# One hybrid layer: gated feed-forwards, state-space mixing, attention and gated projection

A Trainium2 kernel in Tile, and a series of changes to it. Each change is traced through the code, then its result is given.

The kernel runs one layer over two 128-row blocks held as residual tiles in SBUF, with weights streamed by DMA in quarters of up to four 128-row slices. Each fp32 operand of a weight product is split into a high and a low part, and TensorE sums three partial products into PSUM banks from the pools `acc` (four one-bank slots) and `aux` (two two-bank slots). Pairs of column blocks can go through `Seven`, which replaces eight block products by seven and combines the banks on VectorE and ScalarE. Deferred work is held in generators that `step()` advances between matmul groups. Slots come from tagged pools, semaphores are placed from the recorded tile accesses, and `pin` keeps chosen instructions in program order.

## The inputs

The reference program's inputs, by name, type and shape:

~~~text
x: float32 [1, 256, 2048]
p: float32 [1, 1, 256, 256]
ffn1_norm: float32 [1, 2048]
ffn1_w_gate: float32 [1, 2048, 5632]
ffn1_w_up: float32 [1, 2048, 5632]
ffn1_w_down: float32 [1, 5632, 2048]
mix_norm: float32 [1, 2048]
w_in: float32 [1, 2048, 4096]
ssm_lambda_re: float32 [1, 64, 64]
ssm_lambda_im: float32 [1, 64, 64]
ssm_b_re: float32 [1, 64, 64, 16]
ssm_b_im: float32 [1, 64, 64, 16]
ssm_c_re: float32 [1, 64, 16, 64]
ssm_c_im: float32 [1, 64, 16, 64]
ssm_log_dt: float32 [1, 64]
ssm_d: float32 [1, 1024]
ssm_w_glu: float32 [1, 1024, 1024]
ssm_b_glu: float32 [1, 1024]
q_norm: float32 [1, 128]
k_norm: float32 [1, 128]
out_norm_ssm: float32 [1, 1024]
out_norm_sb: float32 [1, 1024]
w_out: float32 [1, 2048, 2048]
ffn2_norm: float32 [1, 2048]
ffn2_w_gate: float32 [1, 2048, 5632]
ffn2_w_up: float32 [1, 2048, 5632]
ffn2_w_down: float32 [1, 5632, 2048]
ple_norm: float32 [1, 2048]
w_ple_gate: float32 [1, 2048, 2048]
w_ple_proj: float32 [1, 256, 2048]
ple_post_norm: float32 [1, 2048]
~~~

## The kernel

This version passes the check below. Parts that the changes do not touch are left out, as marked.

~~~python
import math
from contextlib import ExitStack, contextmanager
import concourse.bass as bass
import concourse.tile as tile
from concourse import mybir
from concourse._compat import with_exitstack
from concourse.masks import make_identity
F32 = mybir.dt.float32
F32R = mybir.dt.float32r
I32 = mybir.dt.int32
AF = mybir.ActivationFunctionType
ALU = mybir.AluOpType
AX = mybir.AxisListType
P = 128
EPS = 1e-6
LAMBDA_RE_MAX = -1e-4
MAGIC = 12582912.0
LOG2E = 1.4426950408889634
LN2_HI = 0.693359375
LN2_LO = -2.12194440e-4
PI2_HI = 6.28125
PI2_MID = 0.0019350051879882812
PI2_LO = 2.0 * math.pi - PI2_HI - PI2_MID
NB = 512
SL = 4
COLUMNS = ["ffn1_norm", "mix_norm", "ffn2_norm", "ple_norm", "out_norm_ssm", "out_norm_sb", "ssm_b_glu", "ssm_d",
           "q_norm", "k_norm"]
@with_exitstack
def layer_kernel(ctx: ExitStack, tc: tile.TileContext, a: dict, shapes: dict, out: bass.AP):
    nc = tc.nc
    _, T, D = shapes["x"]
    F = shapes["ffn1_w_gate"][2]
    SW = shapes["ssm_d"][1]
    NG, NP = shapes["ssm_lambda_re"][1:]
    HC = shapes["ssm_b_re"][3]
    DH = shapes["q_norm"][1]
    NH = (shapes["w_in"][2] - SW) // 3 // DH
    PD = shapes["p"][3]
    TT = T // P
    ND = D // NB
    KD = D // P
    NF = F // NB
    NR = NG // 2
    NC = T // SL
    assert TT == 2 and NP == 64 and HC == 16 and DH == P and NC == 64 and SW == NH * DH
    cpool = ctx.enter_context(tc.tile_pool(name="const", bufs=1))
    smp = ctx.enter_context(tc.tile_pool(name="small", bufs=9))
    wp = ctx.enter_context(tc.tile_pool(name="wts", bufs=4))
    actp = ctx.enter_context(tc.tile_pool(name="act", bufs=1))
    comp = ctx.enter_context(tc.tile_pool(name="com", bufs=1))
    dramp = ctx.enter_context(tc.tile_pool(name="scratch", bufs=1, space=bass.MemoryType.DRAM))
    accp = ctx.enter_context(tc.tile_pool(name="acc", bufs=4, space=bass.MemoryType.PSUM))
    auxp = ctx.enter_context(tc.tile_pool(name="aux", bufs=2, space=bass.MemoryType.PSUM))
    count = [0]
    def uid(s):
        count[0] += 1
        return f"{s}_{count[0]}"
    def get(pool, tag, width=1024, bufs=1):
        return pool.tile([P, width], F32, tag=tag, name=uid(tag), bufs=bufs)
    def com(tag):
        return get(comp, tag, *{"sg": (1024, 1), "h": (1024, 2), "sq": (NB, 1), "mid": (2048, 1)}[tag])
    def phase(name):
        return tc.tile_pool(name=name, bufs=1, reuse_waits="tile")
    def aux(s="aux"):
        return auxp.tile([P, 1024], F32, tag="aux", name=uid(s))
    def acc(s="acc"):
        return accp.tile([P, NB], F32, tag="acc", name=uid(s))
    def small(n=8):
        return smp.tile([P, 8], F32, tag="sm", name=uid("sm"))[:, :n]
    def halves(kind):
        return [
            actp.tile([P, 4, T], F32R, tag=kind + s, name=uid(kind + s), bufs={"n": 4, "h": 2}[kind])
# ... lines 73 to 75 left out
    def start(g):
        beside.append(g)
        return g
    def step():
        for g in list(beside):
            if next(g, beside) is beside:
                beside.remove(g)
    def finish(g):
        for _ in g:
            pass
    def put_off(steps, fn, *args):
        def g():
            for _ in range(steps):
                yield
            fn(*args)
        return start(g())
    def pin(ins):
        return tc.keep_in_program_order(ins)
    ident = cpool.tile([P, P], F32, name="ident")
    make_identity(nc, ident)
    ones = cpool.tile([P, P], F32, name="ones")
    nc.gpsimd.memset(ones, 1.0)
    late_r, ident_r, tri_r, all_r = (cpool.tile([P, P], F32R, name=s + "_r") for s in ("late", "ident", "tri", "all"))
# ... lines 99 to 106 left out
    def place_x():
        for t in range(TT):
            x = wp.tile([P, ND, NB], F32, tag="raw", name=uid("x"), bufs=5)
            xt[t][:] = [x[:, n, :] for n in range(ND)]
    def fetch_x(rows):
        place_x()
        for n in range(ND):
# ... lines 114 to 116 left out
    scr_x = dramp.tile([T, D], F32, name="scr_x")
    def load_x(n):
        for t in range(TT):
            nc.sync.dma_start(xt[t][n], a["x"][0, t * P : (t + 1) * P, n * NB : (n + 1) * NB])
# ... lines 121 to 127 left out
    NCOL = sum(widths)
    gains = cpool.tile([P, NCOL + T], F32, name="gains")
    nc.scalar.dma_start(gains, a["turned"][:, : NCOL + T])
    def col(name, k, n=1):
        c0 = sum(widths[: COLUMNS.index(name)])
        return gains[:, c0 + k : c0 + k + n]
    def split(hi, lo, src, scale=None, pinned=False):
        if scale is None:
            copy = nc.scalar.copy(hi, src)
# ... lines 137 to 140 left out
        else:
            split_each(hi.unsqueeze(1), lo.unsqueeze(1), src.unsqueeze(1), [scale])
    def split_each(hi, lo, src, scales):
        for j, scale in enumerate(scales):
            nc.scalar.activation(hi[:, j], src[:, j], AF.Copy, scale=scale)
        for j, scale in enumerate(scales):
# ... lines 147 to 149 left out
            )
    def rsqrt_mean(ss, n, width):
        ms = small(width)
        nc.vector.tensor_scalar(ms, ss, 1.0 / n, EPS, op0=ALU.mult, op1=ALU.add)
        r = small(width)
        nc.scalar.activation(r, ms, AF.Sqrt)
        nc.vector.reciprocal(r, r)
        t = small(width)
        nc.vector.tensor_tensor(out=t, in0=r, in1=r, op=ALU.mult)
        nc.vector.tensor_tensor(out=t, in0=t, in1=ms, op=ALU.mult)
        nc.vector.tensor_scalar(t, t, -0.5, 1.5, op0=ALU.mult, op1=ALU.add)
        nc.vector.tensor_tensor(out=r, in0=r, in1=t, op=ALU.mult)
        return r
    def turn_blocks(mid, src, t, k0, nk):
        nc.vector.transpose(
            mid[:, :, t, k0 : k0 + nk, :].rearrange("p q f b -> p f q b"),
            src.rearrange("p (f q b) -> p f q b", f=nk, q=4),
        )
    def turn_quarters(out, mid, steps):
        def g():
            for _ in range(steps):
                yield
            for i in range(4):
                for q in range(4):
                    nc.sync.dma_start(
                        out[32 * q : 32 * q + 32].rearrange("p (t i w) -> p t i w", t=TT, i=4)[:, :, i],
                        mid[32 * i : 32 * i + 32, q].rearrange("p t f b -> p t (f b)"),
                    )
                yield
        return start(g())
    def by_tile(out, nk):
        return out.rearrange("p (x f b) -> p f x b", f=nk, b=32)
    def in_32(u):
        return u.rearrange("p j (x b) -> p j x b", b=32)
    def warm_up(n):
        ps = aux()
        for _ in range(n):
            pin(nc.tensor.matmul(ps[:, :P], lhsT=ones, rhs=ones, start=True, stop=True))
    def first_quarters(w, xn):
        rest = com("h")
        raws = [wp.tile([P, 4, NB], F32, tag="raw", name=uid("raw"), bufs=5) for _ in range(2)]
        src = [w[i * NB : (i + 1) * NB, :NB].rearrange("(j p) n -> p j n", p=P) for i in range(2)]
        for j in range(2):
            nc.sync.dma_start(raws[0][:, j, :], src[0][:, j, :])
        nc.scalar.dma_start(rest[:, : 3 * T], a["turned"][:, NCOL + T : NCOL + 4 * T])
        nc.sync.dma_start(raws[0][:, 2:, :], src[0][:, 2:, :])
        second = xn.laid(1)
        for j in range(0, 4, 2):
            nc.sync.dma_start(raws[1][:, j : j + 2, :], src[1][:, j : j + 2, :])
        part = halves("n")
        parts = [[wp.tile([P, 2, NB], F32R, tag=s, name=uid(s)) for s in ("whi", "wlo")] for _ in range(2)]
        for j in range(4):
            xj = rest[:, (j - 1) * T : j * T] if j else gains[:, NCOL:]
            xhi, xlo = (u[:, j, :] for u in part)
            whi, wlo = (u[:, j % 2, :] for u in parts[j // 2])
            gain = col(xn.gain, j)
            if j:
                pin(nc.scalar.activation(xhi, xj, AF.Copy, scale=gain))
            else:
                pin(nc.vector.tensor_scalar(xhi, xj, gain, None, op0=ALU.mult))
            pin(nc.scalar.copy(whi, raws[0][:, j, :]))
            pin(nc.vector.scalar_tensor_tensor(
                out=xlo, in0=xj, scalar=gain, in1=xhi.bitcast(F32), op0=ALU.mult, op1=ALU.subtract
            ))
            pin(nc.vector.tensor_tensor(out=wlo, in0=raws[0][:, j, :], in1=whi.bitcast(F32), op=ALU.subtract))
        xn.parts[0] = part
        xn.parted(1, second.rearrange("p (j s) -> p j s", j=4))
        return [(h, *parts[h]) for h in range(2)], weight_split(raws[1], 4)
    ring = [None, 0]
    def weight_pair():
# ... lines 220 to 222 left out
        return [
            pool.tile([P, 2, NB], F32R, tag=s, name=uid(s), bufs=3 if pool is extra else None) for s in tags
        ]
    @contextmanager
    def sums_phase(name):
        with phase(name) as pool:
            yield pool
            ring[0] = None
    def weight_split(raw, nk, own=None):
        for h in range(nk // 2):
            if own:
                hi, lo = (own.tile([P, 2, NB], F32R, name=uid(s)) for s in ("whi", "wlo"))
            else:
                hi, lo = weight_pair()
            split(hi, lo, raw[:, 2 * h : 2 * h + 2, :])
            yield h, hi, lo
    def weight_halves(w, k0, nk, n0, own=None):
        raw = wp.tile([P, 4, NB], F32, tag="raw", name=uid("raw"), bufs=5)
        src = w[k0 * P : (k0 + nk) * P, n0 : n0 + NB].rearrange("(j p) n -> p j n", p=P)
        nc.sync.dma_start(raw[:, :nk, :], src)
        return weight_split(raw, nk, own)
    def gemm_half(ps, half, ts, start, stop, cols=slice(0, NB)):
        (ahi, alo), (h, hi, lo) = half
        for j in range(2):
            for t in ts:
                lh = ahi[:, 2 * h + j, t * P : (t + 1) * P]
                ll = alo[:, 2 * h + j, t * P : (t + 1) * P]
                nc.tensor.matmul(ps[t], lhsT=lh, rhs=hi[:, j, cols], start=start and j == 0, stop=False)
                nc.tensor.matmul(ps[t], lhsT=ll, rhs=hi[:, j, cols], start=False, stop=False)
        for j in range(2):
            for t in ts:
                lh = ahi[:, 2 * h + j, t * P : (t + 1) * P]
                nc.tensor.matmul(ps[t], lhsT=lh, rhs=lo[:, j, cols], start=False, stop=stop and j == 1)
    def gemm_block(act, w, n0, nkt, first=()):
        ps = [acc(), acc()]
        for k0 in range(0, nkt, 4):
            part = act(k0 // 4)
            quarter = first[k0 // 4] if k0 // 4 < len(first) else weight_halves(w, k0, min(4, nkt - k0), n0)
            for half in list(quarter):
                k = k0 + 2 * half[0]
                gemm_half(ps, (part, half), range(TT), k == 0, k + 2 == nkt)
                if first and half[0] == 0 and k0 + 4 < nkt:
                    act(k0 // 4 + 1)
                step()
        return ps
    def gemm_pair(act, ws, nkt):
        ps = [[acc(), acc()] for _ in ws]
        last = nkt // 4 - 1
        for ks in (range(last - 1), (last - 1,), (last,)):
            for (w, n0), banks in zip(ws, ps):
                for k in ks:
                    part = act(k)
                    for half in list(weight_halves(w, 4 * k, 4, n0)):
                        gemm_half(banks, (part, half), range(TT), k + half[0] == 0, k == last and half[0] == 1)
                        step()
                if last in ks:
                    yield banks
    def gemm_resident(act, w, n0, nkt, own, own_k, parts=1):
        halves = []
        for k0 in range(0, nkt, 4):
            part = act(k0 // 4)
            for half in weight_halves(w, k0, min(4, nkt - k0), n0, own=own if k0 < own_k else None):
                halves.append((part, half))
        for t in range(TT):
            n = parts if t == TT - 1 else 1
            for c in range(n):
                ps = acc()[:, : NB // n]
                for i, half in enumerate(halves):
                    gemm_half({t: ps}, half, (t,), i == 0, i == len(halves) - 1, slice(c * NB // n, (c + 1) * NB // n))
                yield ps
# ... lines 293 to 346 left out
        def rs(self, t):
            return self.r[:, t : t + 1]
    def whole_rows(pool, parts, pinned=False):
        hi, lo = parts
        u = pool.tile([P, 2, NB], F32, tag="sum", name=uid("whole"), bufs=2)
        added = nc.vector.tensor_tensor(
            out=u.rearrange("p j n -> p (j n)"), in0=hi.bitcast(F32).rearrange("p j t -> p (j t)"),
            in1=lo.bitcast(F32).rearrange("p j t -> p (j t)"), op=ALU.add,
        )
        if pinned:
            pin(added)
        return u.rearrange("p j n -> p (j n)").rearrange("p (j x b) -> p j x b", j=4, b=32)
    def sum_forms(pool, u, kind="n"):
        sums = pool.tile([P, 2, NB], F32, tag="sum", name=uid("rows"), bufs=2)
        s = sums.rearrange("p j n -> p (j n)").rearrange("p (z j x b) -> p z j x b", z=4, j=2, b=32)
        (a11, a21), (a12, a22) = ([u[:, k : k + 2, 4 * t : 4 * t + 4] for t in range(TT)] for k in (0, 2))
        for z, (x, y, op) in enumerate((
            (a21, a22, ALU.subtract), (s[:, 0], a11, ALU.subtract),
            (a11, a21, ALU.subtract), (a12, s[:, 1], ALU.add),
        )):
            nc.vector.tensor_tensor(out=s[:, z], in0=x, in1=y, op=op)
        both = halves(kind)
        split(*both, sums.rearrange("p j n -> p (j n)").rearrange("p (z t) -> p z t", z=4))
        return both
    class Seven:
        def __init__(self, act, sums, ws, pool, turns):
            self.act, self.sums, self.ws, self.pool, self.turns = act, sums, ws, pool, turns
            self.banks = {}
            self.begun = set()
        def bank(self, z):
            if z not in self.banks:
                if z in (1, 2, 4, 5):
                    self.banks[z] = acc()
                else:
                    double = aux()
                    for i, zz in enumerate((6, 7) if z in (6, 7) else (3, 8)):
                        self.banks[zz] = double[:, i * NB : (i + 1) * NB]
                    self.banks[6.7 if z in (6, 7) else 3.8] = double
            return self.banks[z]
        def begin(self, z):
            fresh = z not in self.begun
            self.begun.add(z)
            return fresh
        def product(self, z, left, src, final):
            self.multiply(z, left, self.prepare(src), final)
        def prepare(self, src):
            hi, lo = weight_pair()
            self.last = split(hi, lo, src)
            return hi, lo
        def multiply(self, z, left, parts, final):
            hi, lo = parts
            ps = self.bank(z)
            begin = self.begin(z)
            lh, ll = left
            for j in range(2):
                nc.tensor.matmul(ps, lhsT=lh[j], rhs=hi[:, j], start=begin and j == 0, stop=False)
                nc.tensor.matmul(ps, lhsT=ll[j], rhs=hi[:, j], start=False, stop=False)
            for j in range(2):
                nc.tensor.matmul(ps, lhsT=lh[j], rhs=lo[:, j], start=False, stop=z in final and j == 1)
        def add(self, x, y):
            t = self.pool.tile([P, 2, NB], F32, tag="sum", name=uid("sum"), bufs=2)
            nc.vector.tensor_tensor(out=t, in0=x, in1=y, op=ALU.add)
            return t
        def load(self, kb):
            raws = []
            for w, n0 in self.ws:
                raw = wp.tile([P, 4, NB], F32, tag="raw", name=uid("raw"), bufs=5)
                nc.sync.dma_start(
                    raw, w[4 * kb * P : 4 * (kb + 1) * P, n0 : n0 + NB].rearrange("(j p) n -> p j n", p=P)
                )
                raws.append(raw)
            return [raw[:, 2 * h : 2 * h + 2, :] for raw in raws for h in range(2)]
        def lefts(self, kb):
            parts, sums = self.act(kb), self.sums(kb)
            def whole(k, t):
                return [[u[:, 2 * k + j, t * P : (t + 1) * P] for j in range(2)] for u in parts]
            def summed(z):
                return [[u[:, z, j * P : (j + 1) * P] for j in range(2)] for u in sums]
            return whole, summed
        def single(self, kb, one, six, seven):
            b11, b21, b12, b22 = self.load(kb)
            whole, summed = self.lefts(kb)
            final = shared
            t1 = self.add(b11, b12)
            nc.gpsimd.dma_start(b12, b22, accum_op=ALU.add)
            self.product(1, whole(0, 0), b11, final)
            self.product(5, summed(0), t1, final)
# ... lines 434 to 453 left out
            step()
        def chunk(self, kb, final=()):
            if ring[0] is None:
                ring[:] = [self.turns, 0]
            b11, b21, b12, b22 = self.load(kb)
            whole, summed = self.lefts(kb)
            t1 = self.add(b11, b12)
            nc.gpsimd.dma_start(b12, b22, accum_op=ALU.add)
            self.product(1, whole(0, 0), b11, final)
            self.product(5, summed(0), t1, final)
            step()
            t2 = self.add(t1, b22)
            self.product(6, summed(1), t2, final)
            t4 = self.add(t2, b21)
            self.product(4, whole(1, 1), t4, final)
            step()
            self.product(2, whole(1, 0), b21, final)
            self.product(3, summed(3), b22, final)
            copied, rest = self.last
            step()
            with tc.issue_after(copied), tc.issue_after(rest):
                self.product(7, summed(2), b12, final)
            step()
        def column(self, side, kbs, final=False):
            zs = ((2, 4), (3, 8))[side]
            w, n0 = self.ws[side]
            for kb in kbs:
                part = self.act(kb)
                for half in list(weight_halves(w, 4 * kb, 4, n0)):
                    end = final and kb == kbs[-1] and half[0] == 1
                    for t in range(TT):
                        ps = self.bank(zs[t])
                        gemm_half({t: ps}, (part, half), (t,), self.begin(zs[t]), end)
                    step()
    shared = (1, 5, 6, 7)
    def ffn(i, xn, nxt, bg=None):
        wg, wu, wd = (a[f"ffn{i}_w_{s}"][0] for s in ("gate", "up", "down"))
        hT = []
        pools = ExitStack()
        early = 6 if bg else 0
        alone = (3, 5) if bg else ()
        sevens = pools.enter_context(sums_phase(f"sums{i}"))
        hp = pools.enter_context(phase(f"h{i}"))
        side = ExitStack()
        prep = bg(side) if bg else None
        turns = sevens
        sums = []
        mids = {}
        def turned(hp, f, hh):
            pair, n_pair = f // 2, min(2, NF - f // 2 * 2) * 4
            if f % 2 == 0:
                mids[pair] = com("mid")[:, : 128 * TT * n_pair].rearrange(
                    "p (q t f b) -> p q t f b", q=4, t=TT, b=32
                )
            for t in range(TT):
                turn_blocks(mids[pair], hh[:, t * NB : (t + 1) * NB], t, f % 2 * 4, 4)
            if f % 2 or f == NF - 1:
                hf = get(hp, f"hT{pair}", T * n_pair)
                turn_quarters(hf, mids[pair], 8)
                hT.append(by_tile(hf, n_pair))
        for f in range(NF):
# ... lines 515 to 523 left out
            if f >= early or f in alone:
                sg, hh = com("sg"), com("h")
                gate_cols, up_cols = ([u[:, t * NB : (t + 1) * NB] for t in range(TT)] for u in (sg, hh))
                def opened(s, g=gate_cols, u=up_cols):
                    nc.scalar.copy(g[0], s.bank(1))
                    nc.vector.tensor_tensor(out=u[0], in0=s.bank(6), in1=g[0], op=ALU.add)
                    nc.vector.tensor_tensor(out=u[1], in0=s.bank(7), in1=u[0], op=ALU.add)
                def gated(s, g=gate_cols, u=up_cols, hh=hh):
                    for z, (ps, other) in enumerate(((s.bank(2), g[0]), (s.bank(4), u[1]))):
                        nc.vector.tensor_tensor(out=g[z], in0=ps, in1=other, op=ALU.add)
                        nc.scalar.activation(g[z], g[z], AF.Silu, scale=xn.rs(z))
                    v = hh.rearrange("p (t n) -> p t n", t=TT)
                    nc.vector.tensor_tensor(
                        out=v, in0=s.bank(5).unsqueeze(1).to_broadcast([P, TT, NB]), in1=v, op=ALU.subtract
                    )
# ... lines 539 to 570 left out
                continue
            def gate():
                for t in range(TT):
                    nc.scalar.activation(sg[:, t * NB : (t + 1) * NB], pg[t], AF.Silu, scale=xn.rs(t))
# ... lines 575 to 597 left out
        fetch_x(a["x"][0] if bg else scr_x)
        def rows(k):
            return hT[k // 2][:, k % 2 * 4 : k % 2 * 4 + 4]
        def act(k):
# ... lines 602 to 604 left out
        def gather(x, ps, scale):
            nc.vector.scalar_tensor_tensor(out=x, in0=ps, scalar=scale, in1=x, op0=ALU.mult, op1=ALU.add)
        def opened(s, n):
            sg = com("sg")
            one, six = sg[:, :NB], sg[:, NB:]
            nc.scalar.copy(one, s.bank(1))
            nc.vector.tensor_tensor(out=six, in0=s.bank(6), in1=one, op=ALU.add)
            gather(xt[0][n], one, 0.5)
            for t in range(TT):
                gather(xt[t][n + 1], s.bank(5), 0.5)
            gather(xt[0][n + 1], six, -0.5)
            nc.vector.tensor_tensor(out=one, in0=s.bank(7), in1=six, op=ALU.add)
            gather(xt[1][n], one, 0.5)
            gather(xt[1][n + 1], one, -0.5)
# ... lines 619 to 624 left out
        parts, forms = {}, {}
        def kept(kb):
            if kb not in parts:
                if len(parts) == 2:
                    del parts[next(iter(parts))]
                parts[kb] = act(kb)
            return parts[kb]
        def summed(kb):
            if kb not in forms:
                forms[kb] = sum_forms(sevens, rows(kb))
            return forms.pop(kb) if kb == 0 or n else forms[kb]
        for n in range(0, ND, 2):
            def end(side):
                m = n + side
                for t, z in enumerate(((2, 4), (3, 8))[side]):
# ... lines 640 to 660 left out
    NQ = NR // 8
    scr = {
        name: [dramp.tile([P, 1024], F32, name=f"scr_{name}_{q}") for q in range(NQ)] for name in ("m1", "cp", "rot")
    }
    scr_coef = dramp.tile([2 * P, P], F32, name="scr_coef")
    scr_h = dramp.tile([2, HC, NR, SL * HC], F32, name="scr_h")
    rho4 = cpool.tile([P, NR], F32, name="rho4")
    def s5_prep(pools):
# ... lines 669 to 674 left out
        def s(n=1):
            used[0] += n
            return scratch[:, (used[0] - n) * NR : used[0] * NR]
# ... lines 678 to 682 left out
        ti = base.tile([P, NR], I32, name="s5i")
# ... lines 684 to 750 left out
        def like(u, o):
            return u if len(u.shape) == len(o.shape) else u.rearrange("p (q e m) -> p q m e", q=NQ, e=2)
# ... lines 753 to 831 left out
        def temps(n):
            return [get(sub, f"t{i}")[:, :n] for i in range(2)]
# ... lines 834 to 931 left out
    def s5_main(pool, zpool):
# ... lines 933 to 942 left out
        def load_m3(z):
            for g in range(2):
                p0 = 64 * g + HC * z
                nc.gpsimd.dma_start(m3[p0 : p0 + HC, :, HC * z :], scr_h[g, :, :, : (SL - z) * HC])
        def quarter(w, e, i):
            return w[:, e * 512 + i * 256 : e * 512 + (i + 1) * 256]
        def decays(q):
# ... lines 950 to 971 left out
        def both(w):
            return w.rearrange("p (e i c) -> p e i c", e=2, i=2)
        def turns(q, i):
            rot = ld[q]["rot"][:, i * 512 : (i + 1) * 512].rearrange("p (e c) -> p e c", e=2)
            return rot.unsqueeze(2).to_broadcast([P, 2, 2, 256])
# ... lines 977 to 1013 left out
            def through(e, i, r, flip, o, **flags):
                product(flip, o, cp[:, i, 4 * e + r], quarter(pr, e, i)[:, r * NC : (r + 1) * NC], **flags)
            def inside(r, o, **flags):
                product(0, o, m3[:, 8 * q + r], u[:, r * NC : (r + 1) * NC], **flags)
# ... lines 1018 to 1065 left out
    HB = NB // DH
# ... lines 1067 to 1092 left out
    def attn_scores(pool, begins):
        W = NB + 2 * P
# ... lines 1095 to 1128 left out
        def parts(hp):
            ps, sp = st[hp]
            hi = pool.tile([P, W], F32R, tag="sph", name=uid("sph"), bufs=2)
            lo = pool.tile([P, W], F32R, tag="spl", name=uid("spl"), bufs=2)
# ... lines 1133 to 1153 left out
    def rms(steps, sq_acc, n):
        res = []
        def sums():
            ps = aux()
            for t in range(TT):
                pin(nc.tensor.matmul(
                    ps[:, t * P : (t + 1) * P], lhsT=sq_acc[:, t * P : (t + 1) * P], rhs=ones, start=True, stop=True
                ))
            ss = small(TT)
            nc.vector.tensor_copy(ss, ps[:, : 2 * P].rearrange("p (t o) -> p t o", t=2)[:, :, 0])
            res.append(rsqrt_mean(ss, n, TT))
        put_off(steps, sums)
        return res
    def add_square(pool, total, src, first):
        if first:
            nc.scalar.activation(total, src, AF.Square)
# ... lines 1170 to 1198 left out
        split(
            *(u.rearrange("p j (s c) -> p j s c", s=SL) for u in both),
            zt[0][:, :, 4 * k : 4 * k + 4, :].rearrange("p s j c -> p j s c"), pinned=True,
        )
        zs.append(both)
    def glu(pool, zs):
        w = a["ssm_w_glu"][0]
        sq_acc = get(pool, "sqg", T)
        parts = []
        for n in range(SW // NB):
            ps = [acc(), acc()]
            for k0 in range(0, SW // P, 4):
                zhi, zlo = zs[k0 // 4]
                for h, hi, lo in weight_halves(w, k0, 4, n * NB):
                    for part in range(2):
                        for j in range(2):
                            kt = k0 + 2 * h + j
                            for c in range(4):
                                o = ps[c // 2][:, (c % 2) * T : (c % 2 + 1) * T]
                                cs = slice(c * P, (c + 1) * P)
                                zj = 2 * h + j
                                if part == 0:
                                    nc.tensor.matmul(
                                        o, lhsT=hi[:, j, cs], rhs=zhi[:, zj, :], start=kt == 0 and c % 2 == 0,
                                        stop=False, skip_group_check=True,
                                    )
                                    nc.tensor.matmul(
                                        o, lhsT=hi[:, j, cs], rhs=zlo[:, zj, :], start=False, stop=False,
                                        skip_group_check=True,
                                    )
                                else:
                                    nc.tensor.matmul(
                                        o, lhsT=lo[:, j, cs], rhs=zhi[:, zj, :], start=False,
                                        stop=kt == SW // P - 1, skip_group_check=True,
                                    )
                    step()
            sg, y = com("sg"), com("h")
            hi, lo = halves("n")
            for c in range(4):
                nc.scalar.activation(
                    sg[:, c * T : (c + 1) * T], ps[c // 2][:, (c % 2) * T : (c % 2 + 1) * T], AF.Sigmoid,
                    bias=col("ssm_b_glu", 4 * n + c),
                )
            for t in range(TT):
                su = sg.rearrange("p (c s t k) -> p c s t k", c=4, s=SL, t=TT)[:, :, :, t, :]
                zu = zt[0][:, :, 4 * n : 4 * n + 4, t * NC // TT : (t + 1) * NC // TT].rearrange("p s c k -> p c s k")
                yu = y.rearrange("p (c t s k) -> p c s t k", c=4, s=SL, t=TT)[:, :, :, t, :]
                nc.vector.tensor_tensor(out=yu, in0=su, in1=zu, op=ALU.mult)
            split_each(
                hi, lo, y.rearrange("p (c t) -> p c t", t=T), [col("out_norm_ssm", 4 * n + c) for c in range(4)]
            )
            for c in range(4):
                add_square(pool, sq_acc, y[:, c * T : (c + 1) * T], 4 * n + c == 0)
            parts.append((hi, lo))
        return parts, rms(5, sq_acc, SW)
    n1, nm, n2, npl = Normed("ffn1_norm", load_turned), Normed("mix_norm"), Normed("ffn2_norm", kinds="hhnn", late=0), Normed("ple_norm", late=0)
    ffn(1, n1, nm, s5_prep)
    w_in = a["w_in"][0]
    q0, k0, v0 = SW, SW + NH * DH, SW + 2 * NH * DH
    mix, s5p, atp = ExitStack(), ExitStack(), ExitStack()
    mixp = mix.enter_context(phase("mix"))
    pool = s5p.enter_context(phase("s5"))
    s5_main(pool, mixp)
    for n in range(2):
        u_block(pool, n, gemm_block(nm, w_in, n * NB, KD), nm)
    q_scale = small(1)
    nc.vector.tensor_scalar(q_scale, col("q_norm", 0), DH ** -0.5, None, op0=ALU.mult)
    for n in range(2):
        qk_block(mixp, qT, n, gemm_block(nm, w_in, q0 + n * NB, KD), nm, q_scale)
        qk_block(mixp, kT, n, gemm_block(nm, w_in, k0 + n * NB, KD), nm, col("k_norm", 0))
    s5p.close()
    pool = atp.enter_context(phase("attn"))
# ... lines 1271 to 1277 left out
    def values(n, ps):
        for t in range(TT):
            pin(nc.scalar.activation(vt[t][:, n * NB : (n + 1) * NB], ps[t], AF.Copy, scale=nm.rs(t)))
    for n in range(2):
        put_off(2, values, n, gemm_block(nm, w_in, v0 + n * NB, KD))
    put_off(12, attn_out, pool, 1, ysb, sqa)
    yss, rss = glu(pool, zs)
    rsb = rms(9, sqa, NH * DH)
    w_out = a["w_out"][0]
    sides = [w_out[side * SW : (side + 1) * SW, :] for side in range(2)]
    both = gemm_pair(lambda k: yss[k], [(sides[0], n * NB) for n in range(2)], SW // P)
    for n, side in ((0, 0), (1, 0), (0, 1), (1, 1), (2, 0), (2, 1), (3, 0), (3, 1)):
        y, r = ((yss, rss), (ysb, rsb))[side]
        ps = next(both) if n < 2 and not side else gemm_block(lambda k: y[k], sides[side], n * NB, SW // P)
        for t in range(TT):
            nc.vector.scalar_tensor_tensor(
                out=xt[t][n], in0=ps[t], scalar=r[0][:, t : t + 1], in1=xt[t][n], op0=ALU.mult, op1=ALU.add
            )
        if side:
            for t in range(TT):
                nc.gpsimd.dma_start(scr_x[t * P : (t + 1) * P, n * NB : (n + 1) * NB], xt[t][n])
            put_off(0 if n == ND - 1 else 2, n2.block, n)
    atp.close()
    mix.close()
    ffn(2, n2, npl)
    fin = ctx.enter_context(phase("ple"))
    pT = [fin.tile([P, PD // P, T], F32R, name=f"pT{i}") for i in range(2)]
    pg = get(fin, "pg", D)
    def fetch_p():
        rows = com("sq")
        nc.sync.dma_start(rows, a["p_turned"])
        split(pT[0], pT[1], rows.rearrange("p (j t) -> p j t", t=T))
    def fetch_gain():
        nc.sync.dma_start(pg, a["ple_post_norm"][0].partition_broadcast(P))
        put_off(5, nc.scalar.activation, pg, pg, AF.Copy, 0.0, -0.5)
    put_off(7, fetch_gain)
    put_off(12, fetch_p)
    ss = [small(ND) for _ in range(TT)]
    es = [get(fin, f"e{n}") for n in range(ND)]
    def ple(n, t, gate, proj):
        sl = slice(t * NB, (t + 1) * NB)
        nc.vector.tensor_tensor(out=gate[:, sl], in0=proj, in1=gate[:, sl], op=ALU.mult)
        nc.scalar.activation(com("sq"), gate[:, sl], AF.Square, accum_out=ss[t][:, n : n + 1])
        nc.vector.tensor_tensor(
            out=es[n][:, sl], in0=gate[:, sl], in1=pg[:, n * NB : (n + 1) * NB], op=ALU.mult
        )
    def sigmoid(sg, t, ps):
        return nc.scalar.activation(sg[:, t * NB : (t + 1) * NB], ps, AF.Sigmoid, scale=npl.rs(t))
    def gate_block(ps):
        gate = com("h")
        for t in range(TT):
            sigmoid(gate, t, ps[t])
        return gate
    def proj_block(n, gate):
        ps = gemm_block(lambda k: pT, a["w_ple_proj"][0], n * NB, PD // P)
        for t in range(TT):
            ple(n, t, gate, ps[t])
    wg = a["w_ple_gate"][0]
    g0, g1 = es[2:]
    h0, h1 = ([g[:, t * NB : (t + 1) * NB] for t in range(TT)] for g in (g0, g1))
    def opened(s):
        nc.scalar.copy(h0[0], s.bank(1))
        nc.vector.tensor_tensor(out=h1[0], in0=s.bank(6), in1=h0[0], op=ALU.add)
        nc.vector.tensor_tensor(out=h1[1], in0=s.bank(7), in1=h1[0], op=ALU.add)
    def crossed(s):
        v = g1.rearrange("p (t n) -> p t n", t=TT)
        nc.vector.tensor_tensor(
            out=v, in0=s.bank(5).unsqueeze(1).to_broadcast([P, TT, NB]), in1=v, op=ALU.subtract
        )
    def gated(s):
        for t, (ps, other) in enumerate(((s.bank(2), h0[0]), (s.bank(4), h1[1]))):
            nc.vector.tensor_tensor(out=h0[t], in0=ps, in1=other, op=ALU.add)
            sigmoid(g0, t, h0[t])
        crossed(s)
    with sums_phase("sums3") as sevens:
        forms = {1: sum_forms(sevens, whole_rows(sevens, npl(1)), "h")}
        s = Seven(npl, forms.get, ((wg, 0), (wg, NB)), sevens, sevens)
        s.column(0, (0,))
        s.column(1, (0,))
        s.chunk(1, shared)
        put_off(0, opened, s)
        s.column(0, (2,))
        s.column(1, (2,))
        s.column(0, (3,), True)
        put_off(0, gated, s)
        s.column(1, (3,), True)
        nc.vector.tensor_tensor(out=g1, in0=s.banks[3.8], in1=g1, op=ALU.add)
        for t in range(TT):
            sigmoid(g1, t, h1[t])
    own = ctx.enter_context(phase("own"))
    proj_block(0, g0)
    proj_block(1, g1)
    proj_block(2, gate_block(gemm_block(npl, wg, 2 * NB, KD)))
    n = ND - 1
    gate = com("h")
    gates = gemm_resident(npl, a["w_ple_gate"][0], n * NB, KD, own, KD - 8)
    projs = gemm_resident(lambda k: pT, a["w_ple_proj"][0], n * NB, PD // P, own, PD // P, 2)
    def add(t, n_, r):
        x, g = xt[t][n_], es[n_][:, t * NB : (t + 1) * NB]
        nc.vector.scalar_tensor_tensor(out=x, in0=g, scalar=r, in1=x, op0=ALU.mult, op1=ALU.add)
        nc.sync.dma_start(out[0, t * P : (t + 1) * P, n_ * NB : (n_ + 1) * NB], x)
    t = 0
    sigmoid(gate, t, next(gates))
    ple(n, t, gate, next(projs))
    s = small(1)
    nc.vector.tensor_reduce(out=s, in_=ss[t], axis=AX.X, op=ALU.add)
    r = rsqrt_mean(s, D, 1)
    nc.vector.tensor_scalar(r, r, -2.0, None, op0=ALU.mult)
    for n_ in range(ND):
        add(t, n_, r)
    t = 1
    pin(sigmoid(gate, t, next(gates)))
    pin(nc.scalar.activation(small(1), ones[:, :1], AF.Sqrt))
    W = NB // 2
    early, part, ms, root, r, tmp = (small(1) for _ in range(6))
    nc.vector.tensor_reduce(out=early, in_=ss[t][:, : ND - 1], axis=AX.X, op=ALU.add)
    nc.vector.tensor_scalar(early, early, 1.0 / D, EPS, op0=ALU.mult, op1=ALU.add)
    cols = [slice(t * NB + c * W, t * NB + (c + 1) * W) for c in range(2)]
    def es_part(c):
        pin(nc.gpsimd.tensor_tensor(
            out=es[n][:, cols[c]], in0=gate[:, cols[c]], in1=pg[:, n * NB + c * W : n * NB + (c + 1) * W], op=ALU.mult
        ))
    for c, (ahead, total) in enumerate(((early, part), (part, ms))):
        pin(nc.vector.tensor_tensor(out=gate[:, cols[c]], in0=next(projs), in1=gate[:, cols[c]], op=ALU.mult))
        square = small(1)
        pin(nc.vector.scalar_tensor_tensor(
            out=com("sq")[:, :W], in0=gate[:, cols[c]], scalar=1.0, in1=gate[:, cols[c]], op0=ALU.mult, op1=ALU.mult,
            accum_out=square,
        ))
        if c:
            pin(nc.vector.tensor_scalar(total, square, 1.0 / D, ahead, op0=ALU.mult, op1=ALU.add))
        else:
            pin(nc.gpsimd.tensor_scalar(total, square, 1.0 / D, ahead, op0=ALU.mult, op1=ALU.add))
        es_part(c)
    by_pe = 2
    both = aux()
    pin(nc.tensor.matmul(both[:, :NB], lhsT=ident, rhs=xt[t][by_pe], start=True, stop=False, skip_group_check=True))
    for _ in range(10):
        pin(nc.tensor.matmul(
            both[:, NB:], lhsT=ident_r, rhs=pT[0].rearrange("p j t -> p (j t)"), start=True, stop=True,
            skip_group_check=True,
        ))
    both = both[:, :NB]
# ... lines 1421 to 1424 left out
    diag = own.tile([P, P], F32, name="diag")
    nc.scalar.activation(diag, ident, AF.Copy, scale=r)
    nc.tensor.matmul(
        both, lhsT=diag, rhs=es[by_pe][:, t * NB : (t + 1) * NB], start=False, stop=True, skip_group_check=True
    )
    for n_ in range(ND):
        if n_ != by_pe:
            add(t, n_, r)
    nc.scalar.copy(xt[t][by_pe], both)
    nc.scalar.dma_start(out[0, t * P : (t + 1) * P, by_pe * NB : (by_pe + 1) * NB], xt[t][by_pe])
_INS = ["x", "not_ahead", "ffn1_w_gate", "ffn1_w_up", "ffn1_w_down", "w_in", "ssm_w_glu", "w_out", "ffn2_w_gate", "ffn2_w_up",
        "ffn2_w_down", "w_ple_gate", "w_ple_proj", "ple_post_norm", "turned", "p_turned", "ssm_par",
        "ssm_bc", "ssm_b_turned",
        "ssm_d_laid"]
def steps_order(n):
    import numpy as np
    return np.arange(n).reshape(-1, P // SL, SL).transpose(0, 2, 1).reshape(-1)
def laid_out(inputs):
    import numpy as np
    a = {n: np.asarray(v) for n, v in inputs.items()}
    def turned(v):
        return v.T.reshape(-1, P, v.shape[0]).transpose(1, 0, 2).reshape(P, -1)
    def halves(v):
        v = v.reshape(-1, 2, *v.shape[1:]).copy()
        v[1::2] = v[1::2, ::-1].copy()
        v = v.reshape(-1, 4, 2, *v.shape[1:]).swapaxes(1, 2).reshape(v.shape)
        return np.moveaxis(v, 0, 2).reshape(P, v.shape[0], *v.shape[3:])
    def eights(re, im):
        v = np.stack([halves(re), halves(im)], 2)
        return v.reshape(P, v.shape[1] // 8, -1)
    b = [a[n][0] for n in ("ssm_b_re", "ssm_b_im")]
    c = [a[n][0].transpose(0, 2, 1) for n in ("ssm_c_re", "ssm_c_im")]
    bt = np.stack(b).reshape(2, -1, 8, 2, *b[0].shape[1:]).transpose(3, 5, 1, 0, 2, 4)
    bt = np.repeat(bt.reshape(2, 1, bt.shape[1], -1), SL, 1).reshape(P, -1)
    d = a["ssm_d"][0].reshape(-1, 2, b[0].shape[2]).copy()
    d[1::2] = d[1::2, ::-1].copy()
    dl = np.zeros((4, 2 * d.shape[2], 2, d.shape[0] // 4, d.shape[2]), d.dtype)
    for h in range(d.shape[2]):
        dl[:, h, :, :, h] = d[:, :, h].reshape(-1, 4, 2).transpose(1, 2, 0)
    states = a["ssm_lambda_re"].shape[2]
    order = steps_order(a["x"].shape[1])
    x = a["x"][0][order]
    step = order[:P]
    return {
        "x": x[None],
        "not_ahead": (step[:, None] >= step[None, :]).astype(np.float32),
        "turned": np.concatenate([*(a[n][0].reshape(-1, P).T for n in COLUMNS), turned(x)], 1),
        "p_turned": turned(a["p"][0, 0][order]),
        "ssm_par": np.concatenate(
            [halves(v) for v in (a["ssm_lambda_re"][0], a["ssm_lambda_im"][0],
                                 np.repeat(a["ssm_log_dt"][0], states).reshape(-1, states))], 1
        ),
        "ssm_bc": np.concatenate([eights(*b), eights(*c)], 2).reshape(P, -1),
        "ssm_b_turned": bt,
        "ssm_d_laid": dl.reshape(P, -1),
    }
def kernel(**inputs):
# ... lines 1482 to 1487 left out
    for name in _INS:
        arr = _np.ascontiguousarray(laid[name] if name in laid else inputs[name])
        arrays[f"in_{name}"] = arr
        args[name] = nc.dram_tensor(f"in_{name}", arr.shape, mybir.dt.from_np(arr.dtype), kind="ExternalInput").ap()
    out = nc.dram_tensor("out_x", inputs["x"].shape, F32, kind="ExternalOutput").ap()
# ... lines 1493 to 1499 left out
~~~

## The check

Each version is built for the chip and then run in the instruction-level simulator with its race detector on. The run must end, and the outputs must be finite and agree with the reference within bounds. A version can fail by a data race (a PSUM bank conflict among them), a semaphore race, a deadlock, NaN or inf, wrong values, a read of memory that it has not written, or a refusal by the build. The simulator fills memory that was never written with NaN and refuses most reads of bytes that still belong to an earlier tile. Tile gives a tile its slot at its first write; tiles of one tag take their slots in the order in which the code first writes them, while other ready work may be reordered; a deadlock over slots is found when the kernel is built.

## Change 1, to the kernel above

~~~diff
--- before.py
+++ after.py
@@ -1323,70 +1323,83 @@
         )
     def sigmoid(sg, t, ps):
         return nc.scalar.activation(sg[:, t * NB : (t + 1) * NB], ps, AF.Sigmoid, scale=npl.rs(t))
-    def gate_block(ps):
-        gate = com("h")
-        for t in range(TT):
-            sigmoid(gate, t, ps[t])
-        return gate
     def proj_block(n, gate):
         ps = gemm_block(lambda k: pT, a["w_ple_proj"][0], n * NB, PD // P)
         for t in range(TT):
             ple(n, t, gate, ps[t])
     wg = a["w_ple_gate"][0]
-    g0, g1 = es[2:]
-    h0, h1 = ([g[:, t * NB : (t + 1) * NB] for t in range(TT)] for g in (g0, g1))
-    def opened(s):
+    gates = es[2:]
+    def columns(pair):
+        return ([g[:, t * NB : (t + 1) * NB] for t in range(TT)] for g in gates[2 * pair : 2 * pair + 2])
+    def opened(s, pair):
+        h0, h1 = columns(pair)
         nc.scalar.copy(h0[0], s.bank(1))
         nc.vector.tensor_tensor(out=h1[0], in0=s.bank(6), in1=h0[0], op=ALU.add)
         nc.vector.tensor_tensor(out=h1[1], in0=s.bank(7), in1=h1[0], op=ALU.add)
-    def crossed(s):
-        v = g1.rearrange("p (t n) -> p t n", t=TT)
+    def gated(s, pair):
+        h0, h1 = columns(pair)
+        v = gates[2 * pair + 1].rearrange("p (t n) -> p t n", t=TT)
+        nc.vector.tensor_tensor(out=h0[0], in0=s.bank(2), in1=h0[0], op=ALU.add)
+        nc.vector.tensor_tensor(out=h0[1], in0=s.bank(4), in1=h1[1], op=ALU.add)
+        for t in range(TT):
+            sigmoid(gates[2 * pair], t, h0[t])
         nc.vector.tensor_tensor(
             out=v, in0=s.bank(5).unsqueeze(1).to_broadcast([P, TT, NB]), in1=v, op=ALU.subtract
         )
-    def gated(s):
-        for t, (ps, other) in enumerate(((s.bank(2), h0[0]), (s.bank(4), h1[1]))):
-            nc.vector.tensor_tensor(out=h0[t], in0=ps, in1=other, op=ALU.add)
-            sigmoid(g0, t, h0[t])
-        crossed(s)
     with sums_phase("sums3") as sevens:
         forms = {1: sum_forms(sevens, whole_rows(sevens, npl(1)), "h")}
+        def second_form():
+            forms[2] = sum_forms(sevens, whole_rows(sevens, npl(2)), "h")
         s = Seven(npl, forms.get, ((wg, 0), (wg, NB)), sevens, sevens)
         s.column(0, (0,))
         s.column(1, (0,))
         s.chunk(1, shared)
-        put_off(0, opened, s)
+        put_off(0, opened, s, 0)
         s.column(0, (2,))
         s.column(1, (2,))
         s.column(0, (3,), True)
-        put_off(0, gated, s)
+        put_off(0, gated, s, 0)
+        put_off(2, second_form)
         s.column(1, (3,), True)
-        nc.vector.tensor_tensor(out=g1, in0=s.banks[3.8], in1=g1, op=ALU.add)
+        nc.vector.tensor_tensor(out=gates[1], in0=s.banks[3.8], in1=gates[1], op=ALU.add)
         for t in range(TT):
-            sigmoid(g1, t, h1[t])
+            sigmoid(gates[1], t, gates[1][:, t * NB : (t + 1) * NB])
+        s = Seven(npl, forms.get, ((wg, 2 * NB), (wg, 3 * NB)), sevens, sevens)
+        gates += [com("h"), com("h")]
+        s.chunk(1)
+        s.column(0, (0, 3))
+        s.chunk(2, (*shared, 2, 4))
+        opened(s, 1)
+        gated(s, 1)
     own = ctx.enter_context(phase("own"))
-    proj_block(0, g0)
-    proj_block(1, g1)
-    proj_block(2, gate_block(gemm_block(npl, wg, 2 * NB, KD)))
+    for n in range(ND - 1):
+        proj_block(n, gates[n])
+    gate = gates[n + 1]
     n = ND - 1
-    gate = com("h")
-    gates = gemm_resident(npl, a["w_ple_gate"][0], n * NB, KD, own, KD - 8)
+    last = [(npl(kb), half) for kb in (0, 3) for half in weight_halves(wg, 4 * kb, 4, n * NB, own=own)]
     projs = gemm_resident(lambda k: pT, a["w_ple_proj"][0], n * NB, PD // P, own, PD // P, 2)
+    def last_gate(t):
+        z = (3, 8)[t]
+        for part, half in last:
+            gemm_half({t: s.bank(z)}, (part, half), (t,), s.begin(z), half is last[-1][1])
+        g = gate[:, t * NB : (t + 1) * NB]
+        pin(nc.vector.tensor_tensor(out=g, in0=s.bank(z), in1=g, op=ALU.add))
+        pin(sigmoid(gate, t, g))
     def add(t, n_, r):
         x, g = xt[t][n_], es[n_][:, t * NB : (t + 1) * NB]
         nc.vector.scalar_tensor_tensor(out=x, in0=g, scalar=r, in1=x, op0=ALU.mult, op1=ALU.add)
         nc.sync.dma_start(out[0, t * P : (t + 1) * P, n_ * NB : (n_ + 1) * NB], x)
     t = 0
-    sigmoid(gate, t, next(gates))
+    last_gate(t)
     ple(n, t, gate, next(projs))
-    s = small(1)
-    nc.vector.tensor_reduce(out=s, in_=ss[t], axis=AX.X, op=ALU.add)
-    r = rsqrt_mean(s, D, 1)
+    total = small(1)
+    nc.vector.tensor_reduce(out=total, in_=ss[t], axis=AX.X, op=ALU.add)
+    r = rsqrt_mean(total, D, 1)
     nc.vector.tensor_scalar(r, r, -2.0, None, op0=ALU.mult)
     for n_ in range(ND):
         add(t, n_, r)
     t = 1
-    pin(sigmoid(gate, t, next(gates)))
+    last_gate(t)
     pin(nc.scalar.activation(small(1), ones[:, :1], AF.Sqrt))
     W = NB // 2
     early, part, ms, root, r, tmp = (small(1) for _ in range(6))
~~~

The second pair of `w_ple_gate` column blocks now goes through a second `Seven`, with `second_form` deferred by `put_off(2, ...)` and `last_gate` completing banks 3 and 8 late. Two things are to be checked: whether the second `Seven`'s banks 3 and 8 keep their accumulation until `last_gate` reads them, and whether `second_form`'s tiles of tag `sum` get slots without waiting on later writes of that tag.

In the second `Seven`, `s.chunk(1)` opens bank 3, where `begin(3)` is True. `s.chunk(2, (*shared, 2, 4))` adds with `start` and `stop` False, and `last_gate(0)` adds four halves. Bank 8 is the other 2 KiB of that `aux` tile, opened by `last_gate(1)`; by the Trainium skill's page on PSUM, a first matmul clears the status bits of one bank only. Both sums are kept.

`put_off(2, second_form)` yields at two steps, and the two halves of `s.column(1, (3,), True)` supply both. The third step stands in the second `Seven`'s `s.chunk(1)`, after `t1 = self.add(b11, b12)` and before `t2 = self.add(t1, b22)`. Tag `sum` has `bufs=2`: `t1` holds one slot, and `u` in `whole_rows` takes the other.

`sums` in `sum_forms` needs a third. Its writes are what read `u`, so `u` stays. `t1` is released by the `t2` add, but `t2` is itself a `sum` tile first written after `sums`. So `sums` waits for `t1`, `t1` for `t2`, and `t2` for `sums`: a deadlock, with the chunk's `raw` slots held behind it.

Verdict: it deadlocks.

Result: the version deadlocked.

~~~text
DeadlockException: Deadlock detected!
Tile raw_2819_15110 (needed by I-15111, InstDMACopy from kernel.py::242) is waiting for a slot of tag 'raw' of pool 'wts' (bufs=5); all of that tag's slots are held by raw_2785_14978, raw_2786_14980, raw_2814_15076, x_2342_12725, x_2343_12726.
Tile rows_2795_15009 (needed by I-15010, InstTensorTensor from kernel.py::367) is waiting for a slot of tag 'sum' of pool 'sums3' (bufs=2); all of that tag's slots are held by sum_2787_14982, whole_2794_15007.
If the tiles on a line above must be live at the same time, raise bufs= for their tag or give some of them another tag.
  line 1506, in kernel: with tile.TileContext(nc) as tc:
~~~

## Change 2, to the kernel above

~~~diff
--- before.py
+++ after.py
@@ -185,10 +185,12 @@
         ps = aux()
         for _ in range(n):
             pin(nc.tensor.matmul(ps[:, :P], lhsT=ones, rhs=ones, start=True, stop=True))
+    def quarter(w, kb, n0):
+        return w[n0 // NB, kb].rearrange("p (j n) -> p j n", n=NB)
     def first_quarters(w, xn):
         rest = com("h")
         raws = [wp.tile([P, 4, NB], F32, tag="raw", name=uid("raw"), bufs=5) for _ in range(2)]
-        src = [w[i * NB : (i + 1) * NB, :NB].rearrange("(j p) n -> p j n", p=P) for i in range(2)]
+        src = [quarter(w, i, 0) for i in range(2)]
         for j in range(2):
             nc.sync.dma_start(raws[0][:, j, :], src[0][:, j, :])
         nc.scalar.dma_start(rest[:, : 3 * T], a["turned"][:, NCOL + T : NCOL + 4 * T])
@@ -238,8 +240,7 @@
             yield h, hi, lo
     def weight_halves(w, k0, nk, n0, own=None):
         raw = wp.tile([P, 4, NB], F32, tag="raw", name=uid("raw"), bufs=5)
-        src = w[k0 * P : (k0 + nk) * P, n0 : n0 + NB].rearrange("(j p) n -> p j n", p=P)
-        nc.sync.dma_start(raw[:, :nk, :], src)
+        nc.sync.dma_start(raw[:, :nk, :], quarter(w, k0 // 4, n0))
         return weight_split(raw, nk, own)
     def gemm_half(ps, half, ts, start, stop, cols=slice(0, NB)):
         (ahi, alo), (h, hi, lo) = half
@@ -411,9 +412,7 @@
             raws = []
             for w, n0 in self.ws:
                 raw = wp.tile([P, 4, NB], F32, tag="raw", name=uid("raw"), bufs=5)
-                nc.sync.dma_start(
-                    raw, w[4 * kb * P : 4 * (kb + 1) * P, n0 : n0 + NB].rearrange("(j p) n -> p j n", p=P)
-                )
+                nc.sync.dma_start(raw, quarter(w, kb, n0))
                 raws.append(raw)
             return [raw[:, 2 * h : 2 * h + 2, :] for raw in raws for h in range(2)]
         def lefts(self, kb):
@@ -487,7 +486,7 @@
                     step()
     shared = (1, 5, 6, 7)
     def ffn(i, xn, nxt, bg=None):
-        wg, wu, wd = (a[f"ffn{i}_w_{s}"][0] for s in ("gate", "up", "down"))
+        wg, wu, wd = (a[f"ffn{i}_w_{s}"] for s in ("gate", "up", "down"))
         hT = []
         pools = ExitStack()
         early = 6 if bg else 0
@@ -1202,7 +1201,7 @@
         )
         zs.append(both)
     def glu(pool, zs):
-        w = a["ssm_w_glu"][0]
+        w = a["ssm_w_glu"]
         sq_acc = get(pool, "sqg", T)
         parts = []
         for n in range(SW // NB):
@@ -1253,7 +1252,7 @@
         return parts, rms(5, sq_acc, SW)
     n1, nm, n2, npl = Normed("ffn1_norm", load_turned), Normed("mix_norm"), Normed("ffn2_norm", kinds="hhnn", late=0), Normed("ple_norm", late=0)
     ffn(1, n1, nm, s5_prep)
-    w_in = a["w_in"][0]
+    w_in = a["w_in"]
     q0, k0, v0 = SW, SW + NH * DH, SW + 2 * NH * DH
     mix, s5p, atp = ExitStack(), ExitStack(), ExitStack()
     mixp = mix.enter_context(phase("mix"))
@@ -1283,8 +1282,8 @@
     put_off(12, attn_out, pool, 1, ysb, sqa)
     yss, rss = glu(pool, zs)
     rsb = rms(9, sqa, NH * DH)
-    w_out = a["w_out"][0]
-    sides = [w_out[side * SW : (side + 1) * SW, :] for side in range(2)]
+    KS = SW // NB
+    sides = [a["w_out"][:, side * KS : (side + 1) * KS] for side in range(2)]
     both = gemm_pair(lambda k: yss[k], [(sides[0], n * NB) for n in range(2)], SW // P)
     for n, side in ((0, 0), (1, 0), (0, 1), (1, 1), (2, 0), (2, 1), (3, 0), (3, 1)):
         y, r = ((yss, rss), (ysb, rsb))[side]
@@ -1329,10 +1328,10 @@
             sigmoid(gate, t, ps[t])
         return gate
     def proj_block(n, gate):
-        ps = gemm_block(lambda k: pT, a["w_ple_proj"][0], n * NB, PD // P)
+        ps = gemm_block(lambda k: pT, a["w_ple_proj"], n * NB, PD // P)
         for t in range(TT):
             ple(n, t, gate, ps[t])
-    wg = a["w_ple_gate"][0]
+    wg = a["w_ple_gate"]
     g0, g1 = es[2:]
     h0, h1 = ([g[:, t * NB : (t + 1) * NB] for t in range(TT)] for g in (g0, g1))
     def opened(s):
@@ -1370,8 +1369,8 @@
     proj_block(2, gate_block(gemm_block(npl, wg, 2 * NB, KD)))
     n = ND - 1
     gate = com("h")
-    gates = gemm_resident(npl, a["w_ple_gate"][0], n * NB, KD, own, KD - 8)
-    projs = gemm_resident(lambda k: pT, a["w_ple_proj"][0], n * NB, PD // P, own, PD // P, 2)
+    gates = gemm_resident(npl, a["w_ple_gate"], n * NB, KD, own, KD - 8)
+    projs = gemm_resident(lambda k: pT, a["w_ple_proj"], n * NB, PD // P, own, PD // P, 2)
     def add(t, n_, r):
         x, g = xt[t][n_], es[n_][:, t * NB : (t + 1) * NB]
         nc.vector.scalar_tensor_tensor(out=x, in0=g, scalar=r, in1=x, op0=ALU.mult, op1=ALU.add)
@@ -1436,6 +1435,8 @@
         "ffn2_w_down", "w_ple_gate", "w_ple_proj", "ple_post_norm", "turned", "p_turned", "ssm_par",
         "ssm_bc", "ssm_b_turned",
         "ssm_d_laid"]
+WEIGHTS = ["ffn1_w_gate", "ffn1_w_up", "ffn1_w_down", "w_in", "ssm_w_glu", "w_out", "ffn2_w_gate", "ffn2_w_up",
+           "ffn2_w_down", "w_ple_gate", "w_ple_proj"]
 def steps_order(n):
     import numpy as np
     return np.arange(n).reshape(-1, P // SL, SL).transpose(0, 2, 1).reshape(-1)
@@ -1461,11 +1462,16 @@
     dl = np.zeros((4, 2 * d.shape[2], 2, d.shape[0] // 4, d.shape[2]), d.dtype)
     for h in range(d.shape[2]):
         dl[:, h, :, :, h] = d[:, :, h].reshape(-1, 4, 2).transpose(1, 2, 0)
+    def by_quarters(w):
+        k, n = w.shape
+        rows = min(4 * P, k)
+        return w.reshape(k // rows, rows // P, P, n // NB, NB).transpose(3, 0, 2, 1, 4).reshape(n // NB, k // rows, P, -1)
     states = a["ssm_lambda_re"].shape[2]
     order = steps_order(a["x"].shape[1])
     x = a["x"][0][order]
     step = order[:P]
     return {
+        **{n: by_quarters(a[n][0]) for n in WEIGHTS},
         "x": x[None],
         "not_ahead": (step[:, None] >= step[None, :]).astype(np.float32),
         "turned": np.concatenate([*(a[n][0].reshape(-1, P).T for n in COLUMNS), turned(x)], 1),
~~~

The weight matrices are rearranged on the host into contiguous 128-partition blocks by `by_quarters`, and every weight load fetches its block through `quarter`. Two things are to be checked: whether `quarter(w, kb, n0)` yields the rows and columns of the old slice at every call, `w_ple_proj` and the `w_out` sides included, and whether sizes read from `shapes`, such as `F` and `NH`, still describe the original weights.

`by_quarters` puts element `w[kb * rows + j * P + p, nb * NB + c]` at `[nb, kb, p, j * NB + c]`, with `rows` 512 for long matrices. `quarter(w, k0 // 4, n0)` therefore returns, at `[p, j, c]`, row `k0 * P + j * P + p` and column `n0 + c`, because every `k0` is a multiple of 4 and every `n0` a multiple of `NB`. That is the old slice. `w_ple_proj` has `PD // P` = 2 slices, so `rows` is 256 and `j` runs over 2, which matches `raw[:, :nk, :]`. A side of `w_out` begins at quarter `side * KS`, which is row `side * KS * 512` = `side * SW`.

`layer_kernel` looks up `shapes["ssm_d"]`, `shapes["p"]` and `shapes["q_norm"]`. Neither `_INS` nor the dict from `laid_out` holds these names, so `shapes` cannot be read off the device arrays alone; the original inputs hold every name it needs, and from them `F` and `NH` keep their values.

`s5_main` defines its own `quarter(w, e, i)`, and `gemm_block` has a local variable `quarter`. Both names are local to their functions; `weight_halves`, `first_quarters` and `load` resolve to the new helper.

Verdict: it passes the check.

Result: the version passed the check.

## Change 3, to the kernel above

~~~diff
--- before.py
+++ after.py
@@ -1323,70 +1323,83 @@
         )
     def sigmoid(sg, t, ps):
         return nc.scalar.activation(sg[:, t * NB : (t + 1) * NB], ps, AF.Sigmoid, scale=npl.rs(t))
-    def gate_block(ps):
-        gate = com("h")
-        for t in range(TT):
-            sigmoid(gate, t, ps[t])
-        return gate
     def proj_block(n, gate):
         ps = gemm_block(lambda k: pT, a["w_ple_proj"][0], n * NB, PD // P)
         for t in range(TT):
             ple(n, t, gate, ps[t])
     wg = a["w_ple_gate"][0]
-    g0, g1 = es[2:]
-    h0, h1 = ([g[:, t * NB : (t + 1) * NB] for t in range(TT)] for g in (g0, g1))
-    def opened(s):
+    gates = es[2:]
+    def columns(pair):
+        return ([g[:, t * NB : (t + 1) * NB] for t in range(TT)] for g in gates[2 * pair : 2 * pair + 2])
+    def opened(s, pair):
+        h0, h1 = columns(pair)
         nc.scalar.copy(h0[0], s.bank(1))
         nc.vector.tensor_tensor(out=h1[0], in0=s.bank(6), in1=h0[0], op=ALU.add)
         nc.vector.tensor_tensor(out=h1[1], in0=s.bank(7), in1=h1[0], op=ALU.add)
-    def crossed(s):
-        v = g1.rearrange("p (t n) -> p t n", t=TT)
+    def gated(s, pair):
+        h0, h1 = columns(pair)
+        v = gates[2 * pair + 1].rearrange("p (t n) -> p t n", t=TT)
+        nc.vector.tensor_tensor(out=h0[0], in0=s.bank(2), in1=h0[0], op=ALU.add)
+        nc.vector.tensor_tensor(out=h0[1], in0=s.bank(4), in1=h1[1], op=ALU.add)
+        for t in range(TT):
+            sigmoid(gates[2 * pair], t, h0[t])
         nc.vector.tensor_tensor(
             out=v, in0=s.bank(5).unsqueeze(1).to_broadcast([P, TT, NB]), in1=v, op=ALU.subtract
         )
-    def gated(s):
-        for t, (ps, other) in enumerate(((s.bank(2), h0[0]), (s.bank(4), h1[1]))):
-            nc.vector.tensor_tensor(out=h0[t], in0=ps, in1=other, op=ALU.add)
-            sigmoid(g0, t, h0[t])
-        crossed(s)
     with sums_phase("sums3") as sevens:
         forms = {1: sum_forms(sevens, whole_rows(sevens, npl(1)), "h")}
+        def second_form():
+            forms[2] = sum_forms(sevens, whole_rows(sevens, npl(2)), "h")
         s = Seven(npl, forms.get, ((wg, 0), (wg, NB)), sevens, sevens)
         s.column(0, (0,))
         s.column(1, (0,))
         s.chunk(1, shared)
-        put_off(0, opened, s)
+        put_off(0, opened, s, 0)
         s.column(0, (2,))
         s.column(1, (2,))
+        put_off(0, second_form)
         s.column(0, (3,), True)
-        put_off(0, gated, s)
+        put_off(0, gated, s, 0)
         s.column(1, (3,), True)
-        nc.vector.tensor_tensor(out=g1, in0=s.banks[3.8], in1=g1, op=ALU.add)
+        nc.vector.tensor_tensor(out=gates[1], in0=s.banks[3.8], in1=gates[1], op=ALU.add)
         for t in range(TT):
-            sigmoid(g1, t, h1[t])
+            sigmoid(gates[1], t, gates[1][:, t * NB : (t + 1) * NB])
+        s = Seven(npl, forms.get, ((wg, 2 * NB), (wg, 3 * NB)), sevens, sevens)
+        gates += [com("h"), com("h")]
+        s.chunk(1)
+        s.column(0, (0, 3))
+        s.chunk(2, (*shared, 2, 4))
+        opened(s, 1)
+        gated(s, 1)
     own = ctx.enter_context(phase("own"))
-    proj_block(0, g0)
-    proj_block(1, g1)
-    proj_block(2, gate_block(gemm_block(npl, wg, 2 * NB, KD)))
+    for n in range(ND - 1):
+        proj_block(n, gates[n])
+    gate = gates[n + 1]
     n = ND - 1
-    gate = com("h")
-    gates = gemm_resident(npl, a["w_ple_gate"][0], n * NB, KD, own, KD - 8)
+    last = [(npl(kb), half) for kb in (0, 3) for half in weight_halves(wg, 4 * kb, 4, n * NB, own=own)]
     projs = gemm_resident(lambda k: pT, a["w_ple_proj"][0], n * NB, PD // P, own, PD // P, 2)
+    def last_gate(t):
+        z = (3, 8)[t]
+        for part, half in last:
+            gemm_half({t: s.bank(z)}, (part, half), (t,), s.begin(z), half is last[-1][1])
+        g = gate[:, t * NB : (t + 1) * NB]
+        pin(nc.vector.tensor_tensor(out=g, in0=s.bank(z), in1=g, op=ALU.add))
+        pin(sigmoid(gate, t, g))
     def add(t, n_, r):
         x, g = xt[t][n_], es[n_][:, t * NB : (t + 1) * NB]
         nc.vector.scalar_tensor_tensor(out=x, in0=g, scalar=r, in1=x, op0=ALU.mult, op1=ALU.add)
         nc.sync.dma_start(out[0, t * P : (t + 1) * P, n_ * NB : (n_ + 1) * NB], x)
     t = 0
-    sigmoid(gate, t, next(gates))
+    last_gate(t)
     ple(n, t, gate, next(projs))
-    s = small(1)
-    nc.vector.tensor_reduce(out=s, in_=ss[t], axis=AX.X, op=ALU.add)
-    r = rsqrt_mean(s, D, 1)
+    total = small(1)
+    nc.vector.tensor_reduce(out=total, in_=ss[t], axis=AX.X, op=ALU.add)
+    r = rsqrt_mean(total, D, 1)
     nc.vector.tensor_scalar(r, r, -2.0, None, op0=ALU.mult)
     for n_ in range(ND):
         add(t, n_, r)
     t = 1
-    pin(sigmoid(gate, t, next(gates)))
+    last_gate(t)
     pin(nc.scalar.activation(small(1), ones[:, :1], AF.Sqrt))
     W = NB // 2
     early, part, ms, root, r, tmp = (small(1) for _ in range(6))
~~~

The second pair of `w_ple_gate` column blocks now goes through a second `Seven`, with `second_form` started by `put_off(0, ...)` before the first pair's last columns and `last_gate` completing the final block. Two things are to be checked: whether `second_form` runs where both `sum` slots can be freed by already issued readers, and whether banks 3 and 8 of the second `Seven` accumulate every needed product before `last_gate` reads them.

`put_off(0, second_form)` yields at no step, so it runs at the first `step()` of `s.column(0, (3,), True)`. The first `Seven`'s chunk ended earlier: `t1` was read by product 5 and the `t2` add, `t2` by product 6 and the `t4` add, `t4` by product 4. With `bufs=2`, `u` of `whole_rows` and `sums` of `sum_forms` take the slots of `t2` and `t4`. The readers of `u` are the four adds and subtracts, those of `sums` are two of these four and the `split`, all inside `second_form`. The next `t1` comes later, so each `sum` tile waits only on readers written ahead of it.

Bank 3 is opened by `s.chunk(1)`; `s.chunk(2, (*shared, 2, 4))` and `last_gate(0)` add to it, since `s.begin(3)` is then False. Bank 8 is opened by the first half in `last_gate(1)`. Quarters 0 and 3 arrive there directly; 1 and 2 arrive through the chunks and through `gates[3]`, which `opened(s, 1)` and `gated(s, 1)` fill. The bank pair keeps its `aux` slot: `both = aux()` can take the other, whose banks `opened(s, 1)` has read.

Verdict: it passes the check.

Result: the version passed the check.

## Change 4, on top of change 2

~~~diff
--- before.py
+++ after.py
@@ -1373,7 +1373,9 @@
     projs = gemm_resident(lambda k: pT, a["w_ple_proj"], n * NB, PD // P, own, PD // P, 2)
     def add(t, n_, r):
         x, g = xt[t][n_], es[n_][:, t * NB : (t + 1) * NB]
-        nc.vector.scalar_tensor_tensor(out=x, in0=g, scalar=r, in1=x, op0=ALU.mult, op1=ALU.add)
+        added = nc.vector.scalar_tensor_tensor(out=x, in0=g, scalar=r, in1=x, op0=ALU.mult, op1=ALU.add)
+        if t:
+            pin(added)
         nc.sync.dma_start(out[0, t * P : (t + 1) * P, n_ * NB : (n_ + 1) * NB], x)
     t = 0
     sigmoid(gate, t, next(gates))
@@ -1392,10 +1394,6 @@
     nc.vector.tensor_reduce(out=early, in_=ss[t][:, : ND - 1], axis=AX.X, op=ALU.add)
     nc.vector.tensor_scalar(early, early, 1.0 / D, EPS, op0=ALU.mult, op1=ALU.add)
     cols = [slice(t * NB + c * W, t * NB + (c + 1) * W) for c in range(2)]
-    def es_part(c):
-        pin(nc.gpsimd.tensor_tensor(
-            out=es[n][:, cols[c]], in0=gate[:, cols[c]], in1=pg[:, n * NB + c * W : n * NB + (c + 1) * W], op=ALU.mult
-        ))
     for c, (ahead, total) in enumerate(((early, part), (part, ms))):
         pin(nc.vector.tensor_tensor(out=gate[:, cols[c]], in0=next(projs), in1=gate[:, cols[c]], op=ALU.mult))
         square = small(1)
@@ -1407,7 +1405,6 @@
             pin(nc.vector.tensor_scalar(total, square, 1.0 / D, ahead, op0=ALU.mult, op1=ALU.add))
         else:
             pin(nc.gpsimd.tensor_scalar(total, square, 1.0 / D, ahead, op0=ALU.mult, op1=ALU.add))
-        es_part(c)
     by_pe = 2
     both = aux()
     pin(nc.tensor.matmul(both[:, :NB], lhsT=ident, rhs=xt[t][by_pe], start=True, stop=False, skip_group_check=True))
@@ -1427,6 +1424,9 @@
         both, lhsT=diag, rhs=es[by_pe][:, t * NB : (t + 1) * NB], start=False, stop=True, skip_group_check=True
     )
     for n_ in range(ND):
+        if n_ == n:
+            sl = slice(t * NB, (t + 1) * NB)
+            pin(nc.vector.tensor_tensor(out=es[n][:, sl], in0=gate[:, sl], in1=pg[:, n * NB :], op=ALU.mult))
         if n_ != by_pe:
             add(t, n_, r)
     nc.scalar.copy(xt[t][by_pe], both)
~~~

The two GpSimd `es_part` multiplies for the last block become one pinned vector multiply inside the final loop, and the `add` operations for `t = 1` are pinned too. Two things are to be checked: whether the `t = 1` half of `es[n]` is written before anything reads it, and whether the pinned vector instructions wait only on work that can complete ahead of them.

`cols[0]` and `cols[1]` are columns 512 to 767 and 768 to 1023, and `sl` is 512 to 1023, so the new multiply covers the bytes of both `es_part` calls. Its `gate` operand is complete: the two `next(projs)` multiplies stand above it. The reader of this half of `es[n]` is `add(t, n_, r)` in the same trip, just below. The `diag` matmul reads `es[by_pe]` with `by_pe = 2`, and the squares read `gate`. The write therefore precedes every read, and the recorded access orders the two vector instructions.

In the lines printed, the pinned vector order of this tail is: both `gate` multiplies with their squares, the second `tensor_scalar`, `add` for blocks 0 and 1, the new multiply, `add` for block 3. The `tensor_scalar` waits on GpSimd for `part`, which needs only `early` and the first `square`, both earlier on VectorE. The adds wait on `r`, which `nc.scalar.activation(diag, ident, AF.Copy, scale=r)` already reads above the loop. Each `add` writes a different `x`, and `es[n]` needs no new slot, so none of these waits on a later instruction.

Verdict: it passes the check.

Result: the version passed the check.
